# A change to a kernel

A Trainium2 kernel in raw Bass. Each change is traced through the code before it is run; then its result is given, and at the end why.

## The inputs

From the reference program:

~~~python
D_MODEL = 2048
BATCH = 1
SEQ = 256
DEPTH = 1
GRID_W = 64
CTX_LEN = 256
MIX_WIDTH = D_MODEL
DA_HEADS = 8
DA_QK_DIM = 64
DA_V_DIM = 2 * DA_QK_DIM
DA_WIDTH = DA_HEADS * DA_V_DIM
NA_HEADS = 8
NA_HEAD_DIM = 128
NA_WIDTH = NA_HEADS * NA_HEAD_DIM
NA_WIN_ROWS = 8
NA_WIN_COLS = 16
Q_BLOCK = 128
ROPE_BASE = 10000.0
NORM_EPS = 1e-6
SUBLN_EPS = 1e-5
IN_COLS = 4 * DA_WIDTH + 4 * NA_WIDTH
NA_OFF = 4 * DA_WIDTH
CHUNK = 64
D_MIX = D_MODEL
D_CONV = D_MIX // 2
D_MLSTM = D_MIX - D_CONV
CONV_K = 3
M_HEADS = 8
M_HEAD_DIM = D_MLSTM // M_HEADS
D_IN = 3 * D_CONV + 4 * D_MLSTM + 2 * M_HEADS
PEER_HEADS = 8
N_KEYS = 128
N_EXPERTS = N_KEYS * N_KEYS
PEER_TOPK = 16
PEER_QDIM = 256
PEER_HALF = PEER_QDIM // 2
PEER_BLOCK = 128
ALPHA = (2 * DEPTH) ** 0.25
BETA = (8 * DEPTH) ** -0.25
LN_EPS = 1e-5
_drawn_inputs = setup_inputs
def setup_inputs(seed=0):
    out = dict(first_inputs(seed))
    for name, value in second_inputs(seed + 1).items():
        if name != "x":
            out[name + "_2"] = value
    return out
def setup_inputs(seed=0):
    import zlib
    import numpy as np
    out = dict(_drawn_inputs(seed))
    spreads = {}
    factors = {'norm_g': 8.0,
     'b_mod': 3.572,
     'lam_q1': 8.0,
     'lam_k1': 8.0,
     'lam_q2': 3.851,
     'lam_k2': 8.0,
     'subln_g': 8.0,
     'rpb': 8.0,
     'ln_in_b_2': 4.67,
     'conv_b_2': 8.0,
     'mh_norm_g_2': 5.159,
     'ln1_b_2': 5.065,
     'ln2_b_2': 5.616}
    for name, (base, spread) in spreads.items():
        noise = np.random.default_rng([zlib.crc32(name.encode()), seed]).standard_normal(out[name].shape)
        drawn = base * np.exp(spread * noise) if base else spread * noise
        out[name] = __import__('jax').numpy.asarray(drawn.astype(out[name].dtype))
    for name, factor in factors.items():
        out[name] = (out[name] * factor).astype(out[name].dtype)
    return out
~~~

## The kernel

This version passes the check below. Parts that the changes do not touch are left out, as marked.

~~~python
import concourse.bass as bass
from concourse import mybir
from contextlib import ExitStack, contextmanager
T = 256
D = 2048
P = 128
KT = D // P
TT = T // P
WA = 1024
HEADS = 8
SLAB = 1024
LAMBDA_INIT = 0.2
# ... lines 13 to 19 left out
C_IDENT, C_ONES, C_TRI, C_IOTA = 0, 128, 256, 384
C_PERM, C_COS, C_SIN, C_NAMASK, C_EYE8 = 512, 640, 896, 1152, 1216
C_KEEP, C_ALL = 512, 1224
H_OFFSET = 212960
@contextmanager
def loop(eng, count, step=1):
    with eng.Fori(0, count // step) as i:
        yield i * step if step > 1 else i
def peer_block_kernel(nc, io):
    F, R = mybir.dt.float32, mybir.dt.float32r
# ... lines 30 to 32 left out
    X = mybir.AxisListType.X
    ds = bass.ds
# ... lines 35 to 38 left out
    def sem(name):
        used.append(nc.alloc_semaphore(name=name))
        return used[-1]
    def clear_last_stage(pool):
        for s in to_clear:
            pool.sem_clear(s)
    @contextmanager
    def stage():
        with nc.Block() as block:
            yield block
        for s in to_clear:
            nc.release_semaphore(s)
        to_clear[:] = used
        used.clear()
    with ctx:
# ... lines 54 to 65 left out
        def past(reg, n, scale=1):
            return n if reg is None else (reg if scale == 1 else reg * scale) + n
        def pairs(eng, before, body, items=2 * HEADS):
            before()
            step = 2 * items // HEADS
            with loop(eng, HEADS - 2, 2) as h:
                for e in range(step):
                    body(h, e)
            for e in range(items - step, items):
                body(None, e)
        def wait_multiplied(eng, reg, n):
            eng.wait_ge(multiplied, halves(reg, n) + 4)
# ... lines 78 to 98 left out
        def round_slab(act, reg, m):
            raw_wait(act, (reg, m))
            for x, half in enumerate(HALVES):
                act.wait_ge(multiplied, halves(reg, m) + (x + 1))
                act.activation(w_hi[m % 2][:, half], raw[:, m % NRAW, half], ACT.Copy).then_inc(hi_ready, 1)
# ... lines 104 to 124 left out
        def token_slab(pe, outs, reg, m, g, x_hi, x_lo):
            for k in range(2):
                pe.wait_ge(lo_ready, halves(reg, m) + (k + 1))
                c = slice(k * 512, (k + 1) * 512)
                kk = 2 * g + k
                for t, out in enumerate(outs):
                    tok = slice(t * P, (t + 1) * P)
                    last = mm3(pe, out, (x_hi[:, kk, tok], x_lo[:, kk, tok]),
                               (w_hi[m % 2][:, c], w_lo[m % 2][:, c]), kk == 0, kk == KT - 1)
                last.then_inc(multiplied, 1)
        PS = ctx.enter_context(nc.psum_tensor("PS", [P, 8, 512], F))
        cst = keep("cst", [P, C_KEEP])
        ident = cst[:, C_IDENT:C_IDENT + P]
# ... lines 138 to 203 left out
        def affine_act(act, b, y, g, z_tr, parted, from_act):
# ... lines 205 to 207 left out
            for k in range(2):
                kk = 2 * b + k
                i = act.activation(y[:, b % 4, k, :], PS[:, BANKS[b % 4], k * T:(k + 1) * T], ACT.Identity,
                                   bias=lnc[:, g + 1, kk:kk + 1], scale=lnc[:, g, kk:kk + 1])
# ... lines 212 to 284 left out
        h_buf = nc.alloc_sbuf_tensor_at("h_buf", [P, TT, D], F, offset=H_OFFSET)
        stats = keep("stats", [P, TT, 4, 6])
        gate_sum = h_buf[:, 0, :]
# ... lines 288 to 290 left out
        with ExitStack() as first:
            def buf(name, shape, dt=F, where=first):
                return where.enter_context(nc.sbuf_tensor(name, shape, dt))
# ... lines 294 to 302 left out
            o_b = buf("o_b", [P, TT, WA])
            ss = buf("ss", [P, 3, HEADS, TT])
            sub_g = buf("sub_g", [P, P])
            late = first.enter_context(ExitStack())
            x_at = nc.sbuf_base
            x_hi = buf("x_hi", [P, KT, 2 * T], R, late)
            x_lo = buf("x_lo", [P, KT, 2 * T], R, late)
            def opening(q_sb, k_sb, v_sb, g_sb, at, ph):
# ... lines 311 to 337 left out
                q_staged, k_staged, shuffled, rotated, turned, copied = (
# ... lines 339 to 360 left out
                with stage() as blk:
                    @blk.sync
                    def _(sp):
# ... lines 364 to 387 left out
                    def _(pool):
                        clear_last_stage(pool)
                        small_load(pool, bm[:, :], io["mod_cols"])
                        small_load(pool, lamv[:, :, :].rearrange("p a b -> p (a b)"), bcast(io["lam_in"]))
                        small_load(pool, csta[:, :], io["consts"][:, C_KEEP:C_ALL])
                        pool.wait_ge(key_lo, 2 * KT)
                        pool.memset(gate_sum, 0.0).then_inc(gate_zero, 1)
                        pool.wait_ge(gate_zero, 1)
                        pool.dma_start(gate_sum[0:1, :], io["gate_bias"]).then_inc(gate_bias, 16)
                        pool.wait_ge(mod_mm, N_MOD)
                        for i in range(N_GATE):
                            if i >= 4:
                                pool.wait_ge(gate_added, i - 3)
                            pool.dma_start(gate_slab(i), src_gate(i)).then_inc(gate_landed[i % 4], 16)
                    @blk.tensor
                    def _(pe):
# ... lines 404 to 468 left out
                        for part, nt in ((0, 4), (1, 2)):
                            for c in range(2):
                                m1 = m0 + 20 + 16 * part + 8 * c
# ... lines 472 to 478 left out
                                b0 = 4 * ((c + 1) % 2)
# ... lines 480 to 482 left out
                    def _(act):
# ... lines 484 to 504 left out
                        def key_round(k):
# ... lines 506 to 508 left out
                            for half in HALF_KEYS:
                                act.activation(w_hi[k % 2][:, half], wk_raw[:, k % 3, half], ACT.Copy).then_inc(key_hi, 1)
                        def row_copy(k):
# ... lines 512 to 514 left out
                            act.activation(srow[:, k % 2, :], PS[:, 6 + k % 2, 0:T], ACT.Copy).then_inc(row_out, 1)
                        def rounded(k):
                            act.wait_ge(affine, k + 1)
                            act.activation(x_hi[:, k, :], xT[:, k, :], ACT.Copy).then_inc(x_round, 1)
# ... lines 519 to 522 left out
                        for k in range(KT):
# ... lines 524 to 529 left out
                            if k == 3:
                                act.wait_ge(lam_asked, 1)
                                act.activation(lam[:, 2:4], lam[:, 0:2], ACT.Exp).then_inc(lam_given, 1)
                        def key_copy(n, at):
                            if n < KB:
                                act.wait_ge(key_done, n + 1)
                            else:
                                act.wait_ge(turned, turn_of(1, n - KB) + 1)
                            act.activation(k_sb[:, n, T:2 * T], PS[:, at, T:2 * T], ACT.Copy)
                            act.activation(staged_k[:, n % KB, :], PS[:, at, 0:T], ACT.Copy).then_inc(k_staged, 1)
# ... lines 540 to 542 left out
                        for n in range(HEADS):
# ... lines 544 to 548 left out
                            if n >= 4:
                                act.wait_ge(turned, turn_of(0, n - 4) + 1)
                            act.activation(staged_q[:, n % 4, :], PS[:, 6 + n % 2, 0:T], ACT.Copy).then_inc(q_staged, 1)
# ... lines 552 to 556 left out
                        for part, dst, nt in ((0, v_sb, 4), (1, g_sb, 2)):
                            for c in range(2):
                                m1 = m0 + 20 + 16 * part + 8 * c
                                for g in range(8):
                                    round_slab(act, None, m1 + g + 1)
                                wait_multiplied(act, None, m1 + 8)
# ... lines 563 to 565 left out
                                i.then_inc(copied, 1)
                    @blk.vector
                    def _(dve):
# ... lines 569 to 575 left out
                        dve.tensor_reduce(pick2[:, :], ident[:, 0:P:16].rearrange("p (j w) -> p w j", w=2), X, ALU.add).then_inc(picks_made, 1)
# ... lines 577 to 602 left out
                        def modulate(k):
# ... lines 604 to 611 left out
                            for w in range(2):
                                part = xT[:, k, w * T:(w + 1) * T]
                                i = dve.tensor_scalar(part, part, ab[:, k, w:w + 1], mk[:, k, 0, w:w + 1], ALU.mult, ALU.add)
                            i.then_inc(affine, 1)
                        def x_rest(k):
                            dve.wait_ge(x_round, k + 1)
                            dve.tensor_tensor(x_lo[:, k, :], xT[:, k, :], x_hi[:, k, :].bitcast(F), ALU.subtract).then_inc(x_split, 1)
                        def lambda_asked():
                            step(dve.tensor_tensor(lamp[:, :, :], lamv[:, 0:4:2, :], lamv[:, 1:4:2, :], ALU.mult))
                            dve.tensor_reduce(lam[:, 0:2], lamp[:, :, :], X, ALU.add).then_inc(lam_asked, 1)
# ... lines 622 to 645 left out
                        def rope(x):
                            is_key, n = TURNS[x]
                            src = staged_k[:, n % KB, :] if is_key else staged_q[:, n % 4, :]
                            dst = (k_sb if is_key else q_sb)[:, n, 0:T]
# ... lines 650 to 655 left out
                            dve.tensor_tensor(dst, roped[:, x % 2, 0, :], roped[:, x % 2, 1, :], ALU.add).then_inc(turned, 1)
                        dve.sem_inc(lo_ready, 2 * N_MOD)
# ... lines 658 to 677 left out
            def weigh_a(dve, step, g, mean, root):
                part = (1.0 - LAMBDA_INIT) ** 2
                if g == 0:
                    dve.tensor_scalar(ss[:, 1, :, :], ss[:, 0, :, :], 1.0 / P / part, 1e-5 / part, ALU.mult, ALU.add)\
                       .then_inc(mean, 1)
                if 1 <= g < 5:
                    g3 = o_b[:, (g - 1) // 2, (g - 1) % 2 * 512:((g - 1) % 2 + 1) * 512].rearrange("p (h c) -> p h c", c=P)
                    step(dve.tensor_tensor(g3, g3, sub_g[:, None, :].broadcast_to([P, 4, P]), ALU.mult))
                if g == 5:
                    dve.wait_ge(root, 1)
                    step(dve.reciprocal(ss[:, 2, :, :], ss[:, 0, :, :]))
                if 6 <= g < 6 + HEADS:
                    for t in range(TT):
                        at = slice((g - 6) * P, (g - 5) * P)
                        dve.scalar_tensor_tensor(o_a[:, t, at], o_a[:, t, at], ss[:, 2, g - 6, t:t + 1], o_b[:, t, at],
                                                 ALU.mult, ALU.mult)
            def mask_bias(dve, n):
                if n == 0:
                    dve.wait_ge(bias_in, 64)
                b = bias[:, n // HEADS, n % HEADS, :].rearrange("p (r c) -> p r c", c=64)
                dve.tensor_tensor(b, b, na_mask[:, None, :].broadcast_to([P, 4, 64]), ALU.add)
            def project(q_a, k_a, v_a, q_sb, k_sb, v_sb, g_sb, ph):
                m0 = base["b"]
                at_ = buf("at_a", [P, 2, 512], F, ph)
                atT = buf("atT_a", [P, 2, 512], F, ph)
                junk = buf("junk_a", [P, P], F, ph)
# ... lines 704 to 709 stand in the diff
                    sem("a_" + x) for x in ("scores", "mx", "nm", "exps", "recips", "recl", "attn", "attnT", "attnT_sb",
                                            "pv", "o_out", "o_squared", "sub_g_in"))
                ITEMS = 2 * HEADS
                SCORE_BANK, TURN_BANK, OUT_BANK = (4, 6), 2, 3
                def feats(e):
                    return slice(e // 2 * P, (e // 2 + 1) * P)
                with stage() as blk:
                    @blk.sync
                    def _(sp):
                        load_slabs(sp, src_b, m0, NRAW, N_WIN_B)
                        load_slabs(sp, src_out, base["out"], 0, NRAW)
                    @blk.gpsimd
                    def _(pool):
                        clear_last_stage(pool)
                        pool.dma_start(sub_g[:, :], bcast(io["subln_g"])).then_inc(sub_g_in, 16)
                        pool.wait_ge(pv, ITEMS)
                        for t in range(TT):
                            for r2 in range(2):
                                r = 2 * t + r2
                                pool.dma_start(bias[64 * r2:64 * r2 + 64, t, :, :],
# ... lines 730 to 732 left out
                        pool.memset(h_buf[:, 1, :], 0.0).then_inc(blank, 1)
                        pool.wait_ge(blank, 1)
                        for c in range(16):
                            pool.dma_start(g_blank[:, c, :], h_buf[:, 1, :]).then_inc(g_blanked, 16)
                    @blk.scalar
                    def _(act):
                        act.sem_inc(acc_free, 2)
                        act.preload_act_table(ACT.Exp)
                        def exponentials(e):
# ... lines 742 to 745 left out
                            for i in range(2):
                                act.activation(pr[:, t, i, :], PS[:, SCORE_BANK[t] + i, :], ACT.Exp, bias=sm[:, t, 2 + i:3 + i],
                                               scale=0.125, accum_out=sm[:, t, 4 + i:5 + i]).then_inc(exps, 1)
                        def turned(e):
                            act.wait_ge(attnT, e + 1)
                            if e >= 2:
                                act.wait_ge(pv, e - 1)
                            act.activation(atT[:, e % 2, :], PS[:, TURN_BANK, :], ACT.Copy).then_inc(attnT_sb, 1)
                        def square(e):
                            act.wait_ge(o_out, e + 1)
                            if e:
                                act.wait_ge(o_squared, e)
                            act.activation(junk[:, :], o_a[:, e % 2, feats(e)], ACT.Square,
                                           accum_out=ss[:, 0, e // 2, e % 2:e % 2 + 1]).then_inc(o_squared, 1)
                        exponentials(0)
                        for i in range(ITEMS):
                            dst, width = (q_sb, T) if i < HEADS else (k_sb, 2 * T)
                            round_slab(act, None, m0 + 2 * i + 1)
                            if i:
                                turned(i - 1)
                            if i + 1 < ITEMS:
                                exponentials(i + 1)
                            round_slab(act, None, m0 + 2 * i + 2)
                            if i:
                                square(i - 1)
# ... lines 771 to 796 stand in the diff
                        def maxima(e):
                            t = e % 2
                            dve.wait_ge(scores, e + 1)
                            dve.tensor_reduce(sm[:, t, 0:2], PS[:, SCORE_BANK[t]:SCORE_BANK[t] + 2, :], X, ALU.max).then_inc(mx, 1)
                            dve.wait_ge(mx, e + 1)
                            dve.tensor_scalar(sm[:, t, 2:4], sm[:, t, 0:2], -0.125, None, ALU.mult).then_inc(nm, 1)
                        def weigh(e):
                            t = e % 2
                            dve.wait_ge(exps, 2 * e + 2)
                            dve.reciprocal(rc[:, e % 4, :], sm[:, t, 4:6]).then_inc(recips, 1)
                            dve.wait_ge(recips, e + 1)
                            dve.scalar_tensor_tensor(sm[:, t, 8:9], rc[:, e % 4, 1:2], lam[:, 7:8], sm[:, t, 4:5],
                                                     ALU.mult, ALU.mult).then_inc(recl, 1)
                            dve.wait_ge(recl, e + 1)
                            if e >= 2:
                                dve.wait_ge(attnT, e - 1)
                            dve.scalar_tensor_tensor(at_[:, t, :], pr[:, t, 1, :], sm[:, t, 8:9], pr[:, t, 0, :],
                                                     ALU.mult, ALU.add).then_inc(attn, 1)
                        def head_out(e):
                            dve.wait_ge(pv, e + 1)
                            dve.tensor_scalar(o_a[:, e % 2, feats(e)], PS[:, OUT_BANK, 0:P], rc[:, e % 4, 0:1], None, ALU.mult)\
                               .then_inc(o_out, 1)
                        maxima(0)
                        weigh(0)
                        for i in range(ITEMS):
                            split_slab(dve, None, m0 + 2 * i + 1)
                            if i + 1 < ITEMS:
                                maxima(i + 1)
                            split_slab(dve, None, m0 + 2 * i + 2)
                            if i:
# ... lines 827 to 843 stand in the diff
                            t = e % 2
                            if e >= 2:
                                pe.wait_ge(exps, 2 * (e - 2) + 2)
                            for i in range(2):
                                r = slice(64 * i, 64 * i + 64)
                                last = pe.matmul(PS[:, SCORE_BANK[t] + i, :], q_a[r, e // 2, t * P:(t + 1) * P], k_a[r, e // 2, :],
                                                 start=True, stop=True)
                            last.then_inc(scores, 1)
                        def turn(e):
                            pe.wait_ge(attn, e + 1)
                            if e:
                                pe.wait_ge(attnT_sb, e)
                            for c in range(4):
                                last = pe.transpose(PS[:, TURN_BANK, c * P:(c + 1) * P], at_[:, e % 2, c * P:(c + 1) * P], ident)
                            last.then_inc(attnT, 1)
                        def product(e):
                            pe.wait_ge(attnT_sb, e + 1)
                            if e:
                                pe.wait_ge(o_out, e)
                            for c in range(4):
                                last = pe.matmul(PS[:, OUT_BANK, 0:P], atT[:, e % 2, c * P:(c + 1) * P], v_a[:, c, feats(e)],
                                                 start=(c == 0), stop=(c == 3))
                            last.then_inc(pv, 1)
                        score(0)
                        score(1)
                        for i in range(ITEMS):
                            cols = slice(0, T) if i < HEADS else slice(0, 2 * T)
                            pe.wait_ge(acc_free, i + 1)
                            feature_slab(pe, PS[:, i % 2, cols], None, m0 + 2 * i, 0, x_hi, x_lo, cols)
                            if i:
                                product(i - 1)
                            feature_slab(pe, PS[:, i % 2, cols], None, m0 + 2 * i + 1, 1, x_hi, x_lo, cols)
# ... lines 876 to 1008 stand in the diff
                k_a = buf("k_a", [P, HEADS, 2 * T], F, ph)
                v_a = buf("v_a", [P, 4, WA], F, ph)
                with ExitStack() as ph2:
                    opening(q_a, k_a, v_a, o_b, q_at, ph2)
                q_b = buf("q_b", [P, HEADS, T], F, ph)
                k_b = buf("k_b", [P, HEADS, 2 * T], F, ph)
                v_b = nc.alloc_sbuf_tensor_at("v_b", [P, 4, WA], F, offset=q_at)
                bias = nc.alloc_sbuf_tensor_at("bias", [P, TT, HEADS, T], F, offset=q_at + 4 * WA * 4)
                gate_b = nc.alloc_sbuf_tensor_at("gate_b", [P, D], F, offset=q_at + (4 * WA + TT * HEADS * T) * 4)
                bias_in, blank = sem("bias_in"), sem("blank")
# ... lines 1019 to 1027 stand in the diff
                oc_lo = buf("oc_lo", [P, KT, T], R, ph)
                final_g = buf("final_g_b", [P, D], F, ph)
                xb = buf("xb", [P, TT, D], F, ph)
                tmp = buf("tmp1", [P, TT, 512], F, ph)
                junk = buf("junk1", [P, 512], F, ph)
                msq = buf("msq", [P, TT, 5], F, ph)
                tr, rnd, cp, ob_gated, xin, gated, resid, squared, asked, given, weighted, scaled, first_tile, padded = (
                    sem(x + "_1") for x in ("tr", "rnd", "cp", "ob_gated", "xin", "gated", "resid",
                                            "squared", "asked", "given", "weighted", "scaled", "first_tile", "padded"))
                m0 = base["out"]
                with stage() as blk:
                    @blk.sync
                    def _(sp):
                        load_slabs(sp, src_out, base["out"], NRAW, N_OUT)
                        load_slabs(sp, src_in2, base["in2"], 0, NRAW)
                    @blk.gpsimd
                    def _(pool):
                        clear_last_stage(pool)
                        pool.dma_start(xb[:, :, :], x_tok).then_inc(xin, 16)
                        pool.dma_start(final_g[:, :], bcast(io["final_g"])).then_inc(xin, 16)
                        pool.dma_start(lnc[:, :, :].rearrange("p a b -> p (a b)"), io["ln_cols"]).then_inc(xin, 16)
                        pool.wait_ge(g_blanked, 256)
                        pool.memset(msq[:, :, 4:5], 1e-6 * D).then_inc(padded, 1)
                    @blk.tensor
                    def _(pe):
                        both = [o_a, o_b]
                        def turn(b):
# ... lines 1055 to 1057 left out
                            for k in range(2):
                                for t in range(TT):
                                    kk = 2 * b + k
                                    src = both[kk // 8][:, t, (kk % 8) * P:(kk % 8 + 1) * P]
                                    last = pe.transpose(PS[:, b % 4, (2 * k + t) * P:(2 * k + t + 1) * P], src, ident)
# ... lines 1063 to 1065 left out
                        for c in range(4):
                            if c >= 2:
                                pe.wait_ge(gated, c - 1)
                            outs = [PS[:, 4 + 2 * (c % 2) + t, :] for t in range(TT)]
# ... lines 1070 to 1077 left out
                    def _(act):
                        def turned(b):
                            act.wait_ge(tr, b + 1)
                            act.activation(oc_hi[:, 2 * b:2 * b + 2, :], PS[:, b % 4, :].rearrange("p (k t) -> p k t", k=2),
                                           ACT.Copy).then_inc(rnd, 1)
                        for b in range(4):
                            turned(b)
                        def square(c, t, before):
                            act.wait_ge(resid, before + t + 1)
                            act.wait_ge(squared, before + t)
                            act.activation(junk[:, :], xb[:, t, c * 512:(c + 1) * 512], ACT.Square,
                                           accum_out=msq[:, t, c:c + 1]).then_inc(squared, 1)
                        def root(t):
                            act.wait_ge(asked, t + 1)
                            act.activation(mv[:, t, 3:4], mv[:, t, 2:3], ACT.Sqrt).then_inc(given, 1)
# ... lines 1093 to 1111 left out
                    def _(dve):
                        step = chain(dve, "dve_out1")
                        def turned(b):
# ... lines 1115 to 1118 left out
                        for t in range(TT):
                            turned(t)
                            dve.tensor_tensor(o_b[:, t, :], o_b[:, t, :], g_late[:, t, :], ALU.mult).then_inc(ob_gated, 1)
# ... lines 1122 to 1142 left out
                        for i in range(N_OUT - 1):
# ... lines 1144 to 1153 left out
                            if c >= 0 and i % 8 == 1:
                                wait_multiplied(dve, None, m0 + 8 * c + 8)
                                gate(c, tiles)
                                dve.sem_inc(gated, 1)
# ... lines 1158 to 1213 left out
        ss = buf2("ss2", [P, 2, 3, P])
# ... lines 1215 to 1226 left out
        (z_tr, from_act, from_dve, head_hi, parted, par_in, wg_round, wg_split, gates_done, zeroed, acc_free, vo_free) = (
            sem(x + "_2") for x in ("z_tr", "from_act", "from_dve", "head_hi", "parted", "par_in", "wg_round", "wg_split",
                                    "gates_done", "zeroed", "acc_free", "vo_free"))
# ... lines 1230 to 1238 left out
        m0 = base["in2"]
        mc = m0 + 64
        mo = base["out2"]
        scale = float(P) ** -0.5
        FINISH = list(range(9, 16)) + list(range(20, 29))
        OUT2 = [(c, g) for c in range(3) for g in range(4)] + [(c, g) for c in range(3) for g in range(4, 8)] + [(3, g) for g in range(8)]
        with stage() as blk:
            @blk.sync
            def _(sp):
                load_slabs(sp, src_in2, base["in2"], NRAW, N_WIN2)
                load_slabs(sp, src_out2, base["out2"], 0, NRAW)
                load_slabs(sp, src_out2, base["out2"], NRAW, N_OUT2)
                load_slabs(sp, src_wq, base["wq"], 0, NRAW)
            @blk.gpsimd
            def _(pool):
# ... lines 1254 to 1274 left out
            def _(pe):
# ... lines 1276 to 1320 left out
                def score(e):
                    w = e % 2
                    if e == 0:
                        pe.wait_ge(vo_free, 4)
                    if e >= 2:
                        pe.wait_ge(wts, e - 1)
                    q, k = q2[:, e, :], k2[:, e, :]
                    pe.matmul(PS[:, w, 0:T], k[:, 0:P], q, start=True, stop=True)
                    pe.matmul(PS[:, w, T:T + P], k[:, P:T], q[:, P:T], start=True, stop=True)
                    pe.matmul(PS[:, 2 + w, 0:T], cst[0:HEADS, C_ONES:C_ONES + P], neg[:, e, :],
                              start=True, stop=True).then_inc(scores, 1)
# ... lines 1332 to 1380 left out
            def _(act):
# ... lines 1382 to 1490 left out
                def root(t):
# ... lines 1492 to 1500 left out
            def _(dve):
# ... lines 1502 to 1682 left out
        GB = 2
# ... lines 1684 to 1705 left out
        with ExitStack() as ph:
# ... lines 1707 to 1729 left out
            tk, sh, g_exp, g_ready, scattered, acc_free = (
# ... lines 1731 to 1737 left out
            part = pick[:, GB:2 * GB, :].rearrange("p a (b t) -> p (a b) t", b=2)
# ... lines 1739 to 1770 left out
            with stage() as blk:
                @blk.sync
                def _(sp):
# ... lines 1774 to 1790 left out
                def _(pool):
# ... lines 1792 to 1836 left out
                def _(pe):
# ... lines 1838 to 1842 left out
                    def score(reg, n):
                        pe.wait_ge(q_free, n + 3 if reg is None else reg + (n + 3))
                        pe.wait_ge(s_free, n + 1 if reg is None else reg + (n + 1))
                        for t in range(TT):
                            last = pe.matmul(PS[:, 4 + n % 2, t * N_KEYS:(t + 1) * N_KEYS], qp[:, n % 2, t * P:(t + 1) * P],
                                             keys[:, n if reg is None else reg + n, :], start=True, stop=True)
                        last.then_inc(s_done, 1)
# ... lines 1850 to 1928 left out
                def _(act):
# ... lines 1930 to 2020 left out
                def _(dve):
# ... lines 2022 to 2053 left out
                    def square(t, half):
                        return eq[:, t, half, :].rearrange("p (k a) -> p k a", k=TOPK)
# ... lines 2056 to 2303 left out
~~~

## The check

Each version is built for the chip and then run in the instruction-level simulator with its race detector on. The run must end, and the outputs must be finite and agree with the reference within bounds. A version can fail by a data race, a semaphore race, a deadlock, NaN or inf, wrong values, a read of memory that it has not written, or a refusal by the build. The simulator fills memory that was never written with NaN and refuses most reads of bytes that still belong to an earlier tile. The race detector takes semaphore waits and drains, with what follows from them, as order. Queue order serves between TensorE's matmuls and transposes, except in the row-tile case below; on another engine it does not order a compute instruction's write after an earlier compute instruction's read, whatever the distance. It also counts as data races, when nothing orders them, two engines on one PSUM bank and 32-partition quadrant, reads included; two matmuls from different row tiles of one tiling mode into one bank and quadrant; and two Pool instructions in which different Q7 cores both read or both write the same 16 partitions, the cores being counted from each operand's start partition. A wait on an engine's compute instruction covers its earlier compute instructions. Most reads of SBUF or PSUM bytes last written under another tensor's name are refused, padding included.

## Change 1, to the kernel above

~~~diff
--- before.py
+++ after.py
@@ -704,6 +704,13 @@
                 sm = buf("sm_a", [P, 2, 12], F, ph)
                 rc = buf("rc_a", [P, 4, 2], F, ph)
                 pr = h_buf[:, 1, :].rearrange("p (t i c) -> p t i c", t=2, i=2)
+                sc = h_buf[:, 0, 0:1024].rearrange("p (t c) -> p t c", t=2)
+                scT = h_buf[:, 0, 1024:2048].rearrange("p (t c) -> p t c", t=2)
+                sm_b = buf("sm_b", [P, 2, 4], F, ph)
+                b_scores, b_biased, b_mx, b_exps, b_recips, b_turned, b_turned_sb, b_pv, b_out = (
+                    sem("b_" + x) for x in ("scores", "biased", "mx", "exps", "recips", "turned", "turned_sb", "pv", "out"))
+                B_SCORE, B_TURN, B_OUT = 6, 2, 3
+                b_scale = float(P) ** -0.5
                 acc_free, copied, mean, root, gate_mm, gate_out = (
                     sem(x) for x in ("acc_free_b", "copied_b", "mean_b", "root_b", "gate_mm", "gate_out"))
                 (scores, mx, nm, exps, recips, recl, attn, attnT, attnT_sb, pv, o_out, o_squared, sub_g_in) = (
@@ -771,26 +778,63 @@
                             wait_multiplied(act, None, m0 + 2 * i + 2)
                             act.activation(dst[:, i % HEADS, :], PS[:, i % 2, 0:width], ACT.Copy).then_inc(acc_free, 1)
                         turned(ITEMS - 1)
-                        for part, dst, nt in ((2, v_sb, 4), (3, g_sb, 2)):
-                            for c in range(2):
-                                m1 = m0 + 16 * part + 8 * c
-                                for g in range(8):
-                                    round_slab(act, None, m1 + g + 1)
-                                    if (part, c, g) == (2, 0, 1):
-                                        square(ITEMS - 1)
-                                    if (part, c, g) == (2, 0, 4):
-                                        act.wait_ge(mean, 1)
-                                        act.activation(ss[:, 0, :, :], ss[:, 1, :, :], ACT.Sqrt).then_inc(root, 1)
-                                    gq = (8 * c + g) // 2 - 1
-                                    if part == 3 and g % 2 == 0 and 0 <= gq < 4:
-                                        act.wait_ge(gate_mm, gq + 1)
-                                        act.activation(gate_b[:, gq * 512:(gq + 1) * 512], PS[:, 6 + gq % 2, :], ACT.Copy)\
-                                           .then_inc(gate_out, 1)
-                                wait_multiplied(act, None, m1 + 8)
-                                for t in range(nt):
-                                    i = act.activation(dst[:, t, c * 512:(c + 1) * 512], PS[:, 4 * ((c + 1) % 2) + t, :],
-                                                       ACT.Copy if part == 2 else ACT.Silu)
-                                i.then_inc(copied, 1)
+                        def exponential_b(e):
+                            t = e % 2
+                            act.wait_ge(b_mx, e + 1)
+                            act.activation(sc[:, t, :], sc[:, t, :], ACT.Exp, bias=sm_b[:, t, 0:1],
+                                           accum_out=sm_b[:, t, 1:2]).then_inc(b_exps, 1)
+                        def turned_b(e):
+                            act.wait_ge(b_turned, e + 1)
+                            if e >= 2:
+                                act.wait_ge(b_pv, e - 1)
+                            act.activation(scT[:, e % 2, :], PS[:, B_TURN, :], ACT.Copy).then_inc(b_turned_sb, 1)
+                        def head_out_b(e):
+                            act.wait_ge(b_pv, e + 1)
+                            act.wait_ge(b_recips, e + 1)
+                            act.activation(o_b[:, e % 2, feats(e)], PS[:, B_OUT, 0:P], ACT.Copy, scale=sm_b[:, e % 2, 2:3]).then_inc(b_out, 1)
+                        for c in range(2):
+                            m1 = m0 + 32 + 8 * c
+                            for g in range(8):
+                                round_slab(act, None, m1 + g + 1)
+                                if (c, g) == (0, 1):
+                                    square(ITEMS - 1)
+                                if (c, g) == (0, 2):
+                                    act.wait_ge(mean, 1)
+                                    act.activation(ss[:, 0, :, :], ss[:, 1, :, :], ACT.Sqrt).then_inc(root, 1)
+                                gq = g - 4
+                                if c == 0 and gq >= 0:
+                                    act.wait_ge(gate_mm, gq + 1)
+                                    act.activation(gate_b[:, gq * 512:(gq + 1) * 512], PS[:, gq % 2, :], ACT.Copy).then_inc(gate_out, 1)
+                                if (c, g) == (1, 7):
+                                    act.preload_act_table(ACT.Exp)
+                                    exponential_b(0)
+                            wait_multiplied(act, None, m1 + 8)
+                            for t in range(4):
+                                i = act.activation(v_sb[:, t, c * 512:(c + 1) * 512], PS[:, 4 * ((c + 1) % 2) + t, :], ACT.Copy)
+                            i.then_inc(copied, 1)
+                        for i in range(ITEMS):
+                            round_slab(act, None, m0 + 48 + i + 1)
+                            if i:
+                                turned_b(i - 1)
+                            if i + 1 < ITEMS:
+                                exponential_b(i + 1)
+                            else:
+                                act.preload_act_table(ACT.Silu)
+                            if i >= 2:
+                                head_out_b(i - 2)
+                            if i == 8:
+                                for t in range(2):
+                                    act.activation(g_sb[:, t, 0:512], PS[:, 4 + t, :], ACT.Copy).then_inc(copied, 1)
+                            if i == ITEMS - 1:
+                                act.wait_ge(copied, 4)
+                                for t in range(2):
+                                    act.activation(g_sb[:, t, 0:512], g_sb[:, t, 0:512], ACT.Silu)
+                        wait_multiplied(act, None, m0 + 64)
+                        turned_b(ITEMS - 1)
+                        for t in range(2):
+                            act.activation(g_sb[:, t, 512:1024], PS[:, t, :], ACT.Silu)
+                        head_out_b(ITEMS - 2)
+                        head_out_b(ITEMS - 1)
                     @blk.vector
                     def _(dve):
                         step = chain(dve, "dve_b")
@@ -827,17 +871,40 @@
                                 head_out(i - 1)
                             if i + 1 < ITEMS:
                                 weigh(i + 1)
+                        def add_bias(e):
+                            t = e % 2
+                            dve.wait_ge(b_scores, e + 1)
+                            if e >= 2:
+                                dve.wait_ge(b_turned, e - 1)
+                            dve.scalar_tensor_tensor(sc[:, t, 0:T], PS[:, B_SCORE + t, 0:T], b_scale, bias[:, t, e // 2, :],
+                                                     ALU.mult, ALU.add)
+                            dve.tensor_scalar(sc[:, t, T:2 * T], PS[:, B_SCORE + t, T:2 * T], b_scale, None, ALU.mult).then_inc(b_biased, 1)
+                            dve.wait_ge(b_biased, e + 1)
+                            if e >= 2:
+                                dve.wait_ge(b_out, e - 1)
+                            dve.tensor_reduce(sm_b[:, t, 0:1], sc[:, t, :], X, ALU.max, negate=True).then_inc(b_mx, 1)
+                        def reciprocal_b(e):
+                            dve.wait_ge(b_exps, e + 1)
+                            dve.reciprocal(sm_b[:, e % 2, 2:3], sm_b[:, e % 2, 1:2]).then_inc(b_recips, 1)
                         for g in range(32):
                             split_slab(dve, None, m0 + 32 + g + 1)
                             if g == 0:
                                 head_out(ITEMS - 1)
-                            if g == 2:
                                 dve.wait_ge(o_squared, ITEMS)
+                            if g == 1:
                                 dve.wait_ge(sub_g_in, 16)
-                            if g >= 2:
-                                weigh_a(dve, step, g - 2, mean, root)
-                            if 8 <= g < 8 + 2 * HEADS:
-                                mask_bias(dve, g - 8)
+                            if g < 16:
+                                weigh_a(dve, step, g, mean, root)
+                            if 4 <= g < 12:
+                                mask_bias(dve, 2 * g - 8)
+                                mask_bias(dve, 2 * g - 7)
+                            if g == 14:
+                                dve.wait_ge(gate_mm, 4)
+                            if g >= 14:
+                                if g - 14 < ITEMS:
+                                    add_bias(g - 14)
+                            if g >= 16:
+                                reciprocal_b(g - 16)
                     @blk.tensor
                     def _(pe):
                         def score(e):
@@ -876,133 +943,63 @@
                             turn(i)
                             if i + 2 < ITEMS:
                                 score(i + 2)
-                        for part, nt in ((2, 4), (3, 2)):
-                            for c in range(2):
-                                m1 = m0 + 16 * part + 8 * c
-                                if part == 2 and c == 1:
-                                    pe.wait_ge(acc_free, 18)
-                                    pe.wait_ge(o_out, ITEMS)
-                                if part == 3:
-                                    pe.wait_ge(copied, c + 1)
-                                b0 = 4 * ((c + 1) % 2)
-                                for g in range(8):
-                                    token_slab(pe, [PS[:, b0 + t, :] for t in range(nt)], None, m1 + g, g, x_hi, x_lo)
-                                    if (part, c, g) == (2, 0, 0):
-                                        product(ITEMS - 1)
-                                    if (part, c) == (3, 0) and g % 2:
-                                        gq = g // 2
-                                        if gq >= 2:
-                                            pe.wait_ge(gate_out, gq - 1)
-                                        pe.matmul(PS[:, 6 + gq % 2, :], cst[:, C_ONES:C_ONES + P],
-                                                  gate_sum[:, gq * 512:(gq + 1) * 512], start=True, stop=True).then_inc(gate_mm, 1)
-            def attend_b(q_sb, k_sb, v_sb, g_sb, bias, ph):
-                qs = nc.alloc_sbuf_tensor_at("qs_b", [P, 2, T], F, offset=x_at)
-                sc, at_, atT = (nc.alloc_sbuf_tensor_at(x, [P, 2, 512], F, offset=x_at + (2 * i + 1) * 2048)
-                                for i, x in enumerate(("sc_b", "at_b", "atT_b")))
-                sm = buf("sm_b", [P, 2, 4], F, ph)
-                names = ("head_in", "scores", "biased", "mx", "exps", "recips", "attnT", "attnT_sb", "pv", "o_out")
-                head_in, scores, biased, mx, exps, recips, attnT, attnT_sb, pv, o_out = (
-                    sem("b_" + x) for x in names)
-                scale = float(P) ** -0.5
-                with stage() as blk:
-                    @blk.gpsimd
-                    def _(pool):
-                        clear_last_stage(pool)
-                        def stage_head(reg, n):
-                            pool.tensor_copy(qs[:, n % 2, :], q_sb[:, past(reg, n), :]).then_inc(head_in, 1)
-                        pool.sem_inc(head_in, 1)
-                        stage_head(None, 1)
-                        with loop(pool, HEADS - 2, 2) as h:
-                            for n in range(2, 4):
-                                pool.wait_ge(scores, h * 2 + 2 * (n - 1))
-                                stage_head(h, n)
-                    @blk.tensor
-                    def _(pe):
-                        def score(reg, e):
-                            w, t = e // 2 % 2, e % 2
-                            first_head = reg is None and e < 2
-                            if t == 0 and not first_head:
-                                pe.wait_ge(head_in, past(reg, e // 2 + 1))
+                        def score_b(e):
+                            t = e % 2
                             if e >= 2:
-                                pe.wait_ge(biased, past(reg, e - 1, 2))
-                            q = q_sb if first_head else qs
-                            pe.matmul(PS[:, t, :], q[:, w, t * P:(t + 1) * P], k_sb[:, past(reg, e // 2), :],
-                                      start=True, stop=True).then_inc(scores, 1)
-                        def start():
-                            pe.sem_inc(o_out, 2)
-                            score(None, 0)
-                            score(None, 1)
-                        def item(reg, e):
-                            t = e % 2
-                            pe.wait_ge(exps, past(reg, e + 1, 2))
+                                pe.wait_ge(b_biased, e - 1)
+                            pe.matmul(PS[:, B_SCORE + t, :], q_sb[:, e // 2, t * P:(t + 1) * P], k_sb[:, e // 2, :],
+                                      start=True, stop=True).then_inc(b_scores, 1)
+                        def turn_b(e):
+                            pe.wait_ge(b_exps, e + 1)
+                            if e:
+                                pe.wait_ge(b_turned_sb, e)
                             for c in range(4):
-                                last = pe.transpose(PS[:, 4 + t, c * P:(c + 1) * P], at_[:, t, c * P:(c + 1) * P], ident)
-                            last.then_inc(attnT, 1)
-                            if reg is not None or e + 2 < 2 * HEADS:
-                                score(reg, e + 2)
-                            pe.wait_ge(attnT_sb, past(reg, e + 1, 2))
-                            pe.wait_ge(o_out, past(reg, e + 1, 2))
+                                last = pe.transpose(PS[:, B_TURN, c * P:(c + 1) * P], sc[:, e % 2, c * P:(c + 1) * P], ident)
+                            last.then_inc(b_turned, 1)
+                        def product_b(e):
+                            pe.wait_ge(b_turned_sb, e + 1)
+                            if e:
+                                pe.wait_ge(b_out, e)
                             for c in range(4):
-                                head = e // 2 * P
-                                feats = slice(head, head + P) if reg is None else ds(reg * P + head, P)
-                                last = pe.matmul(PS[:, 6 + t, 0:P], atT[:, t, c * P:(c + 1) * P], v_sb[:, c, feats],
+                                last = pe.matmul(PS[:, B_OUT, 0:P], scT[:, e % 2, c * P:(c + 1) * P], v_sb[:, c, feats(e)],
                                                  start=(c == 0), stop=(c == 3))
-                            last.then_inc(pv, 1)
-                        pairs(pe, start, item)
-                    @blk.vector
-                    def _(dve):
-                        def add_bias(reg, e):
-                            t = e % 2
-                            dve.wait_ge(scores, past(reg, e + 1, 2))
-                            dve.scalar_tensor_tensor(sc[:, t, 0:T], PS[:, t, 0:T], scale, bias[:, t, past(reg, e // 2), :],
-                                                     ALU.mult, ALU.add)
-                            dve.tensor_scalar(sc[:, t, T:2 * T], PS[:, t, T:2 * T], scale, None, ALU.mult).then_inc(biased, 1)
-                            dve.wait_ge(biased, past(reg, e + 1, 2))
-                            dve.tensor_reduce(sm[:, t, 0:1], sc[:, t, :], X, ALU.max, negate=True).then_inc(mx, 1)
-                        def item(reg, e):
-                            t = e % 2
-                            dve.wait_ge(exps, past(reg, e + 1, 2))
-                            dve.wait_ge(o_out, past(reg, e + 1, 2))
-                            dve.reciprocal(sm[:, t, 2:3], sm[:, t, 1:2]).then_inc(recips, 1)
-                            if reg is not None or e + 2 < 2 * HEADS:
-                                add_bias(reg, e + 2)
-                        def start():
-                            add_bias(None, 0)
-                            add_bias(None, 1)
-                        pairs(dve, start, item)
-                    @blk.scalar
-                    def _(act):
-                        act.preload_act_table(ACT.Exp)
-                        def exponential(reg, e):
-                            t = e % 2
-                            act.wait_ge(mx, past(reg, e + 1, 2))
-                            act.activation(at_[:, t, :], sc[:, t, :], ACT.Exp, bias=sm[:, t, 0:1],
-                                           accum_out=sm[:, t, 1:2]).then_inc(exps, 1)
-                        def head_out(reg, e):
-                            t = e % 2
-                            act.wait_ge(pv, past(reg, e + 1, 2))
-                            act.wait_ge(recips, past(reg, e + 1, 2))
-                            head = e // 2 * P
-                            feats = slice(head, head + P) if reg is None else ds(reg * P + head, P)
-                            act.activation(o_b[:, t, feats], PS[:, 6 + t, 0:P], ACT.Copy,
-                                           scale=sm[:, t, 2:3]).then_inc(o_out, 1)
-                        def item(reg, e):
-                            t = e % 2
-                            act.wait_ge(attnT, past(reg, e + 1, 2))
-                            act.activation(atT[:, t, :], PS[:, 4 + t, :], ACT.Copy).then_inc(attnT_sb, 1)
-                            if e:
-                                head_out(reg, e - 1)
-                            if reg is not None or e + 1 < 2 * HEADS:
-                                exponential(reg, e + 1)
-                        exponential(None, 0)
-                        for e in range(2):
-                            item(None, e)
-                        with loop(act, HEADS - 2, 2) as h:
-                            for e in range(2, 6):
-                                item(h, e)
-                        for e in range(2 * HEADS - 2, 2 * HEADS):
-                            item(None, e)
-                        head_out(None, 2 * HEADS - 1)
+                            last.then_inc(b_pv, 1)
+                        for c in range(2):
+                            m1 = m0 + 32 + 8 * c
+                            if c == 1:
+                                pe.wait_ge(gate_out, 4)
+                                pe.wait_ge(o_out, ITEMS)
+                            b0 = 4 * ((c + 1) % 2)
+                            for g in range(8):
+                                token_slab(pe, [PS[:, b0 + t, :] for t in range(4)], None, m1 + g, g, x_hi, x_lo)
+                                if (c, g) == (0, 0):
+                                    product(ITEMS - 1)
+                                gq = g - 3
+                                if c == 0 and 0 <= gq < 4:
+                                    if gq < 2:
+                                        pe.wait_ge(acc_free, 18)
+                                    else:
+                                        pe.wait_ge(gate_out, gq - 1)
+                                    pe.matmul(PS[:, gq % 2, :], cst[:, C_ONES:C_ONES + P],
+                                              gate_sum[:, gq * 512:(gq + 1) * 512], start=True, stop=True).then_inc(gate_mm, 1)
+                                if c == 1 and g >= 5 and g < 7:
+                                    if g == 5:
+                                        pe.wait_ge(copied, 1)
+                                    score_b(g - 5)
+                        for i in range(ITEMS):
+                            c, g = i // 8, i % 8
+                            if i == 8:
+                                pe.wait_ge(copied, 2)
+                            outs = [PS[:, (4, 0)[c] + t, :] for t in range(2)]
+                            token_slab(pe, outs, None, m0 + 48 + i, g, x_hi, x_lo)
+                            if i == 0:
+                                pe.wait_ge(copied, 2)
+                            if i:
+                                product_b(i - 1)
+                            turn_b(i)
+                            if i + 2 < ITEMS:
+                                score_b(i + 2)
+                        product_b(ITEMS - 1)
             with ExitStack() as ph:
                 q_at = nc.sbuf_base
                 q_a = buf("q_a", [P, HEADS, T], F, ph)
@@ -1019,9 +1016,6 @@
                 g_late = nc.alloc_sbuf_tensor_at("g_b", [P, TT, WA], F, offset=nc.sbuf_base)
                 with ExitStack() as ph2:
                     project(q_a, k_a, v_a, q_b, k_b, v_b, g_late, ph2)
-                with ExitStack() as ph2:
-                    buf("rest_b", [P, TT * WA], F, ph2)
-                    attend_b(q_b, k_b, v_b, g_late, bias, ph2)
             late.close()
             with ExitStack() as ph:
                 oc_hi = buf("oc_hi", [P, KT, T], R, ph)
~~~

### Trace

1. The diff, hunk by hunk.
 - Allocations: `sc` and `scT` are views of `h_buf[:, 0, :]` (the bytes of `gate_sum`). `sm_b` is [P, 2, 4]. Nine `b_` semaphores are added, with banks `B_SCORE` 6 and 7, `B_TURN` 2 and `B_OUT` 3.
 - ScalarE: the v rounds carry the gate copies (banks 0 and 1) and `exponential_b(0)`. A 16-item g loop carries `turned_b`, `exponential_b` and `head_out_b`, and copies banks 4, 5 into `g_sb`; banks 0, 1 follow after the loop.
 - VectorE: `add_bias` and `reciprocal_b` join the 32-slab loop. `weigh_a` and `mask_bias` move earlier.
 - TensorE: `score_b`, `turn_b` and `product_b` are added, and the gate matmuls move to banks 0 and 1 in v half c=0. `attend_b` goes, with its waits on `head_in`, `biased`, `exps`, `attnT_sb` and `o_out` and its `sem_inc(o_out, 2)`.
 - The `rest_b` and `attend_b` call goes.

2. Storage of `sc`. Could VectorE write it while the gate matmuls still read `gate_sum`? At g=14 stands `dve.wait_ge(gate_mm, 4)`, before `add_bias(0)`. Four gate matmuls (gq=0..3) increment it, so the reads are over. Both are views of `h_buf`, so the name is the same. `scT` is first written by `turned_b(0)`, behind `b_turned` >= 1, behind `b_exps`, `b_mx` and the same wait. Closed.

3. Gate banks. The matmul for gq=0 follows slab m0+35 and waits `acc_free` 18, which is 2 + 16 copies out of banks 0 and 1. gq=2 waits `gate_out` 1 and gq=3 waits 2. ScalarE serves gq=0 at g=4 with `gate_mm` 1, which TensorE gave at g=3. v half c=1 takes banks 0 to 3 after `gate_out` 4 and `o_out` 16. `gate_b` begins 8192 floats past `q_at`, in old `v_a`, whose last reader `product(15)` is ahead of the gate matmuls on TensorE. Closed.

4. The early `weigh_a`. g=0 waits `o_squared` 16, which `square(15)` gives after ScalarE rounds m0+34. Could that round depend on the stalled VectorE? `halves` is left out, but the pairing of `halves(m) + (x+1)` with a two-slot ring, and of `+ 4` with the end of slab n-1, fits a wait for slab m-2, here m0+32. Its low part was split before g=0. The `mean` and `root` pair follows at g=0, ScalarE (0,2) and g=5. No cycle there.

5. Masked bias. `mask_bias` covers 0..15 at g=4..11, and `add_bias(0)` reads at g=14. The order comes through `lo_ready` from the splits at g=12, waited on by TensorE in slab m0+45, then `score_b(0)`, then `b_scores` 1. Closed by semaphores.

6. Score banks. `score_b(0)` writes bank 6 after `copied` 1, the end of the four copies from banks 4 to 7. `score_b(1)` follows at g=6 into bank 7. g-slab i=0 writes banks 4 and 5, also behind `copied` 1. `turn_b(0)` writes bank 2 after `copied` 2. Closed.

7. `g_sb` half 0. The copy at i=8 has no `wait_multiplied`. Is slab m0+55 finished? ScalarE has just rounded m0+57, which by the reading in step 4 waits for slab m0+55. It holds if that reading does.

8. First trips of the new VectorE chain. At g=14 `add_bias(0)` waits `b_scores` 1 and gives `b_biased` 1 and `b_mx` 1. At g=15 `add_bias(1)` waits `b_scores` 2 and gives `b_mx` 2. Neither has e >= 2, so neither waits on `b_out`. ScalarE at (1,7) runs `exponential_b(0)`: `b_exps` 1. In the g loop, TensorE runs `turn_b(0)`: `b_turned` 1. `score_b(2)` needs `b_biased` 1 and gives `b_scores` 3.

9. g=16 on VectorE. After the split of m0+49 the code runs `add_bias(g - 14)`, that is `add_bias(2)`, and only afterwards `reciprocal_b(g - 16)`, that is `reciprocal_b(0)`. In `add_bias(2)`, `b_scores` >= 3 and `b_turned` >= 1 are met. `b_biased` reaches 3. Then comes
 `if e >= 2: dve.wait_ge(b_out, e - 1)`,
 which asks `b_out` >= 1. Who supplies it?

10. `b_out` has one incrementing line, the activation in `head_out_b`. Its first call is `head_out_b(0)`, at ScalarE i=2. It begins with `act.wait_ge(b_pv, 1)` and `act.wait_ge(b_recips, e + 1)`, that is `b_recips` >= 1. `b_recips` is incremented only in `reciprocal_b`. `reciprocal_b(0)` stands behind `add_bias(2)` on the in-order VectorE queue.

11. Might another engine or an initial credit open the ring? `b_out` and `b_recips` are new names, and no `sem_inc` on either appears. The removed stage primed its `o_out` with 2 and ran the reciprocal before `add_bias(reg, e + 2)`; neither survives. The waiting VectorE also withholds the split of m0+50, so TensorE soon stalls too. The Trainium skill's hang page names an unsatisfiable set of semaphore waits as a usual cause of a hang, and this is one.

12. Is it general? For item e, `add_bias(e+2)` needs `b_out` >= e+1, hence `head_out_b(e)`, hence `reciprocal_b(e)`, which is issued after it. The ring closes at the first such item on every schedule.

13. Space and the remaining operands. `sm_b` is 32 bytes per partition and replaces one of that size, and `rest_b` is gone. `g_late` covers 8192 bytes, the bytes of `at_a` and `atT_a`, both idle by i=8; `sm_b` lies above. The new PSUM operands are used by TensorE, VectorE and ScalarE only. Nothing found there precedes the ring.

14. Forecast: the earlier accesses examined close, while the ring of `b_out`, `b_recips` and the VectorE queue order at g=16 is certain. The run should stop there with VectorE waiting for `b_out` 1 and ScalarE for `b_recips` 1.

Verdict before the run: it deadlocks (chance of passing: 2 in 100).

### Result

The version deadlocked.

~~~text
DeadlockException: Deadlock detected!
simulate(): machine quiescent with 35 timeline(s) still parked — deadlock:
  core 0 I-16744: parked on SemWait { wait: SyncWait { sync_type: semaphore, id: 105, ant_name: Some("lo_ready"), wait_mode: sem_ge_reg, wait_value: None, wait_reg: Some("SP_tmp_3613") }, receive_overhead_ns: 0 }
  core 0 I-4193: parked on SemWait { wait: SyncWait { sync_type: semaphore, id: 165, ant_name: Some("b_mx"), wait_mode: sem_ge_imm, wait_value: Some(3), wait_reg: None }, receive_overhead_ns: 8 }
  core 0 I-4859: parked on SemWait { wait: SyncWait { sync_type: semaphore, id: 171, ant_name: Some("b_out"), wait_mode: sem_ge_imm, wait_value: Some(1), wait_reg: None }, receive_overhead_ns: 7 }
  core 0 I-6608: parked on SemWait { wait: SyncWait { sync_type: semaphore, id: 105, ant_name: Some("lo_ready"), wait_mode: sem_ge_imm, wait_value: Some(333), wait_reg: None }, receive_overhead_ns: 29 }
[cut]
~~~

## Trying a fix

VectorE waits for `b_out` 1 in `add_bias(2)` at g=16, as step 9 says. ScalarE, however, waits for `b_mx` 3, not step 14's `b_recips` 1: at i=1 it is in `exponential_b(2)`, ahead of `head_out_b(0)` at i=2. `b_mx` 3 comes only from `add_bias(2)`, so the added wait on `b_out` closes two rings, one through `b_mx` and one through `b_recips`. Reordering alone leaves the first. The `lo_ready` waits follow; the message is cut. The reduce writes column 0, whose reader `b_turned` already covers; `b_out` is needed for column 2, so the wait belongs in `reciprocal_b`. The reciprocal must also precede `add_bias(e + 2)`, else `exponential_b(e + 2)` overwrites column 1 unordered with its read.

~~~diff
--- before.py
+++ after.py
@@ -881,9 +881,9 @@
                             dve.tensor_scalar(sc[:, t, T:2 * T], PS[:, B_SCORE + t, T:2 * T], b_scale, None, ALU.mult).then_inc(b_biased, 1)
                             dve.wait_ge(b_biased, e + 1)
-                            if e >= 2:
-                                dve.wait_ge(b_out, e - 1)
                             dve.tensor_reduce(sm_b[:, t, 0:1], sc[:, t, :], X, ALU.max, negate=True).then_inc(b_mx, 1)
                         def reciprocal_b(e):
                             dve.wait_ge(b_exps, e + 1)
+                            if e >= 2:
+                                dve.wait_ge(b_out, e - 1)
                             dve.reciprocal(sm_b[:, e % 2, 2:3], sm_b[:, e % 2, 1:2]).then_inc(b_recips, 1)
                         for g in range(32):
@@ -901,9 +901,9 @@
                             if g == 14:
                                 dve.wait_ge(gate_mm, 4)
+                            if g >= 16:
+                                reciprocal_b(g - 16)
                             if g >= 14:
                                 if g - 14 < ITEMS:
                                     add_bias(g - 14)
-                            if g >= 16:
-                                reciprocal_b(g - 16)
                     @blk.tensor
                     def _(pe):
~~~

`add_bias(2)` now needs only `b_scores` 3 and `b_turned` 1, so `b_mx` 3 releases ScalarE. `reciprocal_b(e)` waits for `head_out_b(e - 2)` at ScalarE i=e, whose own needs come from earlier VectorE trips. Columns 0, 1 and 2 of `sm_b` are ordered by `b_turned`, `b_mx` and `b_out`. No count or space changes. The risk is a left-out slab wait or a fault in the later g copies that the deadlock hid. Chance of passing: 84 in 100.

The patched version passed the check.

The pass confirms that both rings are gone and that no fault hidden behind them shows; the patched version was not run on a chip. The patch cures the fault: each `sm_b` column keeps a guard. Neither the moved wait nor the swap was tested alone. Instead of the moved wait, the reciprocals could have four slots of their own, as `rc` does with `e % 4`; the swap would still be needed for column 1 (not run).

## Why change 1 failed

The deciding rule comes from the code: an in-order queue cannot pass a wait whose increment depends on a later instruction of that queue.

Before the change, VectorE waited for `o_out` in `item`, ahead of the reciprocal, with a credit of 2, and only then ran `add_bias(reg, e + 2)`. ScalarE issued `head_out(reg, e - 1)` ahead of `exponential(reg, e + 1)`. A chip would hang too.

The trace in hindsight. Steps 9 and 10 decided it: `add_bias(2)` waits for `b_out` 1 ahead of `reciprocal_b(0)`, a real ring.

Step 14 is false in "ScalarE for `b_recips` 1": ScalarE parks one item earlier, at i=1. The trace never found this second ring, which alone would deadlock even with the reciprocal issued first (not run).

Steps 4 and 7 rested on a reading of left-out slab waits. Step 7 did not need it: at i=8 `turned_b(7)` comes before the `g_sb` copy and waits for `b_turned` 8, which `turn_b(7)` gives after slab m0+55 on TensorE. The patched version keeps that copy unchanged and passed.

To carry over. When a staged loop is software-pipelined into other engines' queues, take each slot-reuse wait, list where its increment is issued, and check that the instruction that gives it, and every instruction ahead of that one on its queue, can complete without the waiting instruction or any later one on the waiting queue; then place the wait at the write that needs it, column by column.
